# A change to a kernel

A Trainium2 kernel in raw Bass. Each change is traced through the code before it is run; then its result is given, and at the end why.

## The inputs

From the reference program:

~~~python
D_MODEL = 1024
BATCH = 1
SEQ = 512
DEPTH = 2
N_META = 16
HG_HEADS = 8
HG_KDIM = 128
HG_VDIM = 128
HG_WIDTH = HG_HEADS * HG_VDIM
HG_QK_WIDTH = HG_HEADS * HG_KDIM
CHUNK = 16
AT_HEADS = 8
AT_HEAD_DIM = 64
AT_WIDTH = AT_HEADS * 2 * AT_HEAD_DIM
MIX_WIDTH = HG_WIDTH + AT_WIDTH
Q_BLOCK = 128
ROPE_THETA = 10000.0
NORM_EPS = 1e-6
F_FLOOR = 1e-30
IN_COLS = (HG_QK_WIDTH, HG_QK_WIDTH, HG_QK_WIDTH, HG_WIDTH, HG_WIDTH,
           AT_WIDTH, AT_WIDTH, AT_WIDTH, AT_WIDTH)
IN_WIDTH = 9216
kernel_name = "hymba_hgrn2_diffattn_encoder"
_drawn_inputs = setup_inputs
def setup_inputs(seed: int = 0) -> dict:
    key = jax.random.key(seed)
    ks = jax.random.split(key, 10)
    f32 = jnp.float32
    return {
        "x": jax.random.normal(ks[0], (BATCH, SEQ, D_MODEL), f32),
        "meta_tokens": jax.random.normal(ks[1], (N_META, D_MODEL), f32),
        "norm_g": 1.0 + 0.02 * jax.random.normal(ks[2], (DEPTH, D_MODEL), f32),
        "w_in": jax.random.normal(ks[3], (DEPTH, D_MODEL, IN_WIDTH), f32) * D_MODEL ** -0.5,
        "hg_lb_logits": jax.random.normal(ks[4], (DEPTH, 2, HG_QK_WIDTH), f32),
        "hg_norm_g": 1.0 + 0.02 * jax.random.normal(ks[5], (DEPTH, HG_VDIM), f32),
        "diff_lambda": 0.1 * jax.random.normal(ks[6], (DEPTH, 4, AT_HEAD_DIM), f32),
        "diff_subln_g": 1.0 + 0.02 * jax.random.normal(ks[7], (DEPTH, 2 * AT_HEAD_DIM), f32),
        "w_out": jax.random.normal(ks[8], (DEPTH, MIX_WIDTH, D_MODEL), f32) * MIX_WIDTH ** -0.5,
        "final_norm_g": 1.0 + 0.02 * jax.random.normal(ks[9], (D_MODEL,), f32),
    }
def setup_inputs(seed=0):
    import zlib
    import numpy as np
    out = dict(_drawn_inputs(seed))
    spreads = {}
    factors = {'hg_norm_g': 4.737, 'diff_subln_g': 6.23, 'final_norm_g': 2.855}
    for name, (base, spread) in spreads.items():
        noise = np.random.default_rng([zlib.crc32(name.encode()), seed]).standard_normal(out[name].shape)
        drawn = base * np.exp(spread * noise) if base else spread * noise
        out[name] = jnp.asarray(drawn.astype(out[name].dtype))
    for name, factor in factors.items():
        out[name] = (out[name] * factor).astype(out[name].dtype)
    return out
~~~

## The kernel

This version passes the check below. Parts that the changes do not touch are left out, as marked.

~~~python
import math
from contextlib import ExitStack
import concourse.bass as bass
import numpy as np
from concourse import mybir
P = 128
DEPTH = 2
D_MODEL = 1024
N_META = 16
SEQ = 512
T = N_META + SEQ
HALF = T // 2
HG_HEADS = 8
AT_HEADS = 8
AT_HEAD_DIM = 64
HEADS = HG_HEADS + AT_HEADS
KT = D_MODEL // P
# ... lines 18 to 23 left out
LEVELS = 8
META_LEVELS = 5
HG_TILES = ("zf", "zb", "q", "v", "g")
AT_TILES = ("aq", "ak", "av", "ag")
LAST = DEPTH - 1
SCALED = ("zf", "zb", "q", "v", "g", "av", "ag")
REAL_ONLY = ("q", "g", "aq", "ag", "outA", "outB", "outC")
STAGE_USE = {"zf": 0, "zb": 1, "g": 2, "aq": 0, "ak": 1, "ag": 2}
# ... lines 32 to 38 left out
EARLY_K = KT - 1
def layer_units():
    units = []
    for c in range(HEADS):
        units += [(what, c, i, c - 1) for i, what in enumerate(HG_TILES if c < HG_HEADS else AT_TILES)]
        if c == HG_HEADS + 1:
            units += [("outA", c, j, c - 1) for j in range(OUT_TILES)]
    units += [("outB", HEADS, j, HEADS - 1) for j in range(EARLY_TILES)]
    units += [("outB", HEADS, j, HEADS) for j in range(EARLY_TILES, EARLY_TILES + 2)]
    units += [("outC", HEADS, 0, HEADS)]
    return units + [("outB", HEADS, j, HEADS) for j in range(EARLY_TILES + 2, OUT_TILES)]
UNITS = layer_units()
LAYER_UNITS = len(UNITS)
FIRST_UNIT = {c: next(i for i, u in enumerate(UNITS) if u[1] == c and u[0] != "outA") for c in range(HEADS)}
OUT_A_END = max(i for i, u in enumerate(UNITS) if u[0] == "outA") + 1
OUT_B = UNITS.index(("outB", HEADS, 0, HEADS - 1))
OUT_LATE = OUT_B + EARLY_TILES
OUT_C = OUT_LATE + 2
TILE_ORDER = (EARLY_TILES, EARLY_TILES + 1, *range(EARLY_TILES), *range(EARLY_TILES + 2, OUT_TILES))
CUT_AFTER = {OUT_C: range(EARLY_TILES + 2), OUT_C + 1: (EARLY_TILES + 2,), OUT_C + 2: (EARLY_TILES + 3,)}
TURN_KEYS = LEVELS + 1
HG_STEPS = LEVELS + 5
KF, KB, QB, QF = range(4)
TURNS = LEVELS - 1
READY = LEVELS + 1
AT_STEPS = 2 * 6 + 1
HG_FEED = (2, 3, 3, 3, 3, 3, 4, 4, 3, 3, 3, 4, 2)
AT_FEED = (3, 3, 3, 2, 2, 3, 2, 3, 2, 3, 2, 2, 2)
LAST_FEED = (3, 3, 3, 3, 2, 2, 2, 2, 2, 2, 2, 1, 1)
STACK_AFTER = {FIRST_UNIT[c] + (12 if c == HG_HEADS + 1 else 6): c - HG_HEADS for c in range(HG_HEADS, HEADS)}
def steps_of(c):
# ... lines 70 to 77 stand in the diff
def fed_units(c):
    fed = [i for i, u in enumerate(UNITS) if u[3] == c]
    return fed[0], fed[-1] + 1
def pieces_per_unit(c):
    return EARLY_K if c == HEADS - 1 else KT
def fed_pieces(c):
    first, end = fed_units(c)
    pieces = [(i, k) for i in range(first, end) for k in range(pieces_per_unit(c))]
    if c == HEADS - 1:
        late = EARLY_K - 1
        two_units = [p for p in pieces if p[0] < first + 2]
        pieces = [p for p in two_units if p[1] < late] + [p for p in two_units if p[1] == late] + \
            pieces[len(two_units):]
    return pieces
def pieces_by(c, s):
    if s < 0:
        return 0
    first, last = fed_units(c)
    pieces = (last - first) * pieces_per_unit(c)
    return round(share_fed(c, s) * pieces)
def units_after(c, s):
    earlier, now = pieces_by(c, s - 2), pieces_by(c, s - 1)
    last = {i: at for at, (i, _) in enumerate(fed_pieces(c))}
    return [i for i, at in last.items() if earlier <= at < now]
def unit_of(tile):
    return next(i for i, u in enumerate(UNITS) if u[0] == "outB" and u[2] == tile)
def short(l, what):
    return l == LAST and what in REAL_ONLY
def query_chunks(l):
    return N_CHUNKS + (l < LAST)
def before(a, full, per):
    return full * min(a, LAST * per) + (full - 1) * max(a - LAST * per, 0)
def turned(n):
    return before(n, 2, HEADS)
def gated_by(l, what, c):
    at = l * (3 * HG_HEADS + AT_HEADS)
    if what == "ag":
        return at + 3 * HG_HEADS + c - HG_HEADS + 1
# ... lines 116 to 155 stand in the diff
    f32r = mybir.dt.float32r
    i32 = mybir.dt.int32
    ALU = mybir.AluOpType
    ACT = mybir.ActivationFunctionType
    X = mybir.AxisListType.X
    N_RAW = 2
    N_CUT = 3
    ctx = ExitStack()
    with ctx:
        def sb(name, shape, dt=f32):
            return ctx.enter_context(nc.sbuf_tensor(name, shape, dt))
        def sem(name):
            return ctx.enter_context(nc.semaphore(name))
        h = sb("h", [P, KT, T])
        u_hi = sb("u_hi", [P, KT, T], f32r)
        u_lo = sb("u_lo", [P, KT, T], f32r)
        mix_hi = sb("mix_hi", [P, 8, T], f32r)
        mix_lo = sb("mix_lo", [P, 8, T], f32r)
        w_raw = sb("w_raw", [P, N_RAW, KT, P])
        w_hi = sb("w_hi", [P, N_CUT, KT, P], f32r)
        w_lo = sb("w_lo", [P, N_CUT, KT, P], f32r)
        masks = sb("masks", [P, LEVELS - 1, P], i32)
        ident = sb("ident", [P, P])
        ones = sb("ones", [P, P])
        cos_sin = sb("cos_sin", [P, 2, T])
        g_in = sb("g_in", [P, DEPTH, KT])
        g_final = sb("g_final", [P, KT])
        g_hg = sb("g_hg", [P, DEPTH])
        g_at = sb("g_at", [P, DEPTH])
# ... lines 185 to 189 left out
        stage = sb("stage", [P, 2, 2, T])
        gate_f = sb("gate_f", [P, 3, T])
# ... lines 192 to 199 left out
        q_stack = sb("q_stack", [P, 2, T], f32r)
        k_stack = sb("k_stack", [P, 2, T], f32r)
        k_low = sb("k_low", [P, 2, T], f32r)
# ... lines 203 to 242 left out
        stage_read = sem("stage_read")
# ... lines 244 to 287 left out
        stack_hi = sem("stack_hi")
        stack_lo = sem("stack_lo")
# ... lines 290 to 296 left out
        def wait_tile(eng, n, k):
# ... lines 298 to 300 left out
            elif tile < EARLY_TILES - 1:
                eng.wait_ge(last_added, (n - 1) * (EARLY_TILES - 1) + tile + 1)
            else:
                t = (n - 1) * LAYER_UNITS + (OUT_C if tile == EARLY_TILES - 1 else unit_of(tile))
                eng.wait_ge(evacuated[t % 2], evac_count(t))
        halves = (slice(0, HALF), slice(HALF, T))
        comps = (slice(0, AT_HEAD_DIM), slice(AT_HEAD_DIM, P))
# ... lines 308 to 312 left out
        def last_out(l, j):
            return pair if j % 2 == 0 else proj[(l * LAYER_UNITS + OUT_C) % 2]
# ... lines 315 to 318 left out
        def block_half(x, m, half):
            first = 0 if m < N_META else N_META
            return x[:, :, first:T].rearrange("p a (b h m) -> p a b h m", h=2, m=m)[:, :, :, half, :]
        def block_totals(a, m, half):
            n = (T if m <= N_META else SEQ) // m
            skip = 1 if m == N_META else 0
            src = gate_f[:, a, 0:T] if m == 1 else \
# ... lines 326 to 331 left out
        def tokens(l, what):
            return slice(N_META if short(l, what) else 0, T)
        def normed(n):
            return slice(N_META if n == DEPTH else 0, T)
        def normed_halves(n):
            return ((0, slice(0, SEQ), normed(n)),) if n == DEPTH else \
                tuple((b, both, keys) for b, keys in enumerate(halves))
# ... lines 339 to 342 left out
        def halves_of(c, first, m, cols_at, n):
            at = ops[:, c % 2, first, cols_at:cols_at + n]
            return bass.AP(tensor=at.tensor, offset=at.offset,
                           ap=[[8 * T, P], [2 * m, n // (2 * m)], [T + m, 2], [1, m]])
        def moved_halves(c, first, m):
            at = 0 if m < N_META else N_META
            whole = halves_of(c, first, m, at, T - at)
            part, blocks, half, one = whole.ap
            return bass.AP(tensor=whole.tensor, offset=whole.offset, ap=[part, half, blocks, one])
        def facing_totals(m, first):
            at = gate_f[:, :, 0:T] if m == 1 else totals[:, :, TOTALS_AT[m]:TOTALS]
# ... lines 354 to 356 left out
            start, stride = (skip + 1, across - 1) if first == KF else (across + skip + 1, -across - 1)
# ... lines 358 to 361 left out
        def _(sp):
            def stack_other(a):
                sp.wait_ge(stack_hi, 4 * (a + 1))
                for comp, rows in enumerate(comps):
                    sp.dma_start(k_stack[comps[1 - comp], comp, :].bitcast(f32),
                                 k_stack[rows, comp, :].bitcast(f32)).then_inc(stacked, 16)
                sp.wait_ge(stack_lo, 4 * a + 2)
                for comp, rows in enumerate(comps):
                    sp.dma_start(q_stack[comps[1 - comp], comp, :].bitcast(f32), gate_f[rows, 2, :])\
# ... lines 371 to 373 left out
            for u in range(DEPTH * LAYER_UNITS):
# ... lines 375 to 385 left out
                if u == LAYER_UNITS:
                    sp.wait_ge(stage_read, 3 * HEADS)
# ... lines 388 to 391 left out
                if u % LAYER_UNITS in STACK_AFTER:
                    stack_other(u // LAYER_UNITS * AT_HEADS + STACK_AFTER[u % LAYER_UNITS])
# ... lines 394 to 398 left out
        def _(pool):
# ... lines 400 to 407 left out
            pool.memset(k_low[:, :, :].bitcast(f32), 0.0).then_inc(pads_set, 1)
# ... lines 409 to 417 left out
            def cut_mixed(n):
                pool.wait_ge(mix_hi_ready, n + 1)
                ts = tokens(n // HEADS, "outA")
                pool.tensor_tensor(mix_lo[:, n % 8, ts], mixed_t[:, ts],
                                   mix_hi[:, n % 8, ts].bitcast(f32), ALU.subtract)\
# ... lines 423 to 431 left out
        def _(act):
# ... lines 433 to 438 left out
            def cut_high(u):
# ... lines 440 to 442 left out
                act.activation(w_hi[:, u % N_CUT, :, :], w_raw[:, u % N_RAW, :, :], ACT.Copy)\
                    .then_inc(hi_cut, 1)
            def square_h(n, k):
                wait_tile(act, n, k)
                if k >= 4:
                    act.wait_ge(h_sq_added, n * (KT - 2) + max(k - 4, 1))
                act.activation(decay[:, k % 4, normed(n)], h[:, tile_order(n)[k], normed(n)], ACT.Square)\
                    .then_inc(h_sq, 1)
            def cut_u_high(l, k):
                tile = tile_order(l)[k]
                if k == 0 and l > 0:
                    act.wait_ge(unit_done, (l - 1) * LAYER_UNITS + OUT_B)
                if k == 0 and l == 0:
                    act.wait_ge(dve_step, 1)
                wait_tile(act, l, k)
                act.activation(u_hi[:, tile, :], h[:, tile, :], ACT.Copy, scale=g_in[:, l, tile:tile + 1])\
                    .then_inc(u_hi_ready, 1)
            def root(n):
                act.wait_ge(h_sq_summed, n + 1)
                if n == DEPTH:
                    act.activation(rms_inv[:, normed(n)], pair[:, 0, 0:SEQ], ACT.Sqrt, bias=eps_count[:, :])\
                        .then_inc(root_ready, 1)
                else:
                    act.activation(two(rms_inv[:, :]), pair[:, :, both], ACT.Sqrt, bias=eps_count[:, :])\
                        .then_inc(root_ready, 1)
            def load_root_table():
                step(act.activation(warm[:, :], eps_count[:, :], ACT.Sqrt))
            def evacuate(l, i):
                what, c, j, _ = UNITS[i]
# ... lines 472 to 487 stand in the diff
                    w = step(act.activation(b, a, ACT.Sigmoid, scale=-1.0))
                    act.activation(a, a, ACT.Sigmoid).then_inc(gated, 1)
                    if t == 0:
                        act.wait_ge(bounds_ready, 1)
                    act.wait_ge(act_step, w)
                    act.activation(ops[:, c % 2, (KF, KB)[d], :], b, ACT.Copy,
                                   scale=one_minus_lb[:, l, row:row + 1]).then_inc(k_scaled, 1)
                elif what in ("g", "ag"):
                    act.wait_ge(evacuated[t % 2], evac_count(t))
                    if what == "g":
                        act.activation(a, b, ACT.Sigmoid).then_inc(gated, 1)
                    else:
                        act.activation(a, b, ACT.Tanh, scale=0.5).then_inc(gated, 1)
            def copy_v(n):
                act.wait_ge(v_turned, n + 1)
                step(act.activation(v_main[:, :, :], main[:, :].rearrange("p (c n) -> p c n", c=4), ACT.Copy))
                act.activation(v_meta[0:N_META, :], meta[0:N_META, 0:P], ACT.Copy).then_inc(v_ready, 1)
            def scale_output(n):
                act.wait_ge(o_inv_ready, n + 1)
                chunks = query_chunks(n // HEADS)
                for j in range(chunks):
                    rows = P if j < N_CHUNKS else N_META
                    ins = act.activation(o_rows[0:rows, j, :], o_rows[0:rows, j, :], ACT.Copy,
                                         scale=o_inv[0:rows, j:j + 1])
                    if j < chunks - 1:
                        step(ins)
                    else:
                        ins.then_inc(o_scaled, 1)
            def copy_diagonal(g):
                act.wait_ge(level_done, g * LEVELS + 1)
                act.activation(score[:, :, :], pair[:, 0, :].rearrange("p (c n) -> p c n", c=N_CHUNKS),
                               ACT.Copy).then_inc(level_read, 1)
            def copy_keys(g, c, lv):
# ... lines 521 to 524 left out
                if lv > 2:
                    act.wait_ge(level_done, g * LEVELS + lv - 1)
                m = 2 ** (lv - 1)
                first = 0 if m < N_META else N_META
                dst = k_level[:, lv % 2, first:T].rearrange("p (b h m) -> p b h m", h=2, m=m)
                act.activation(dst, halves_of(c, KF, m, first, T - first), ACT.Copy).then_inc(k_copied, 1)
            def copy_queries(g, c, lv):
                act.wait_ge(qk_ready, g * READY + lv + 1)
                if lv > 2:
                    act.wait_ge(level_done, g * LEVELS + lv - 1)
                m = 2 ** (lv - 1)
                first = 0 if m < N_META else N_META
                dst = q_level[:, lv % 2, first:T].rearrange("p (b h m) -> p b h m", h=2, m=m)
                act.activation(dst, halves_of(c, QB, m, first, T - first), ACT.Copy).then_inc(q_copied, 1)
            def hgrn(l, c, s):
# ... lines 540 to 550 left out
                if s == TURN_KEYS:
                    copy_v(n)
                    act.wait_ge(k_turned, 2 * g + 1)
                    act.activation(cols[:, 0:4, :], pair[:, 0, :].rearrange("p (c n) -> p c n", c=4),
                                   ACT.Copy).then_inc(k_ready, 1)
                if s == TURN_KEYS + 1:
                    act.wait_ge(k_turned, 2 * g + 2)
                    step(act.activation(cols[:, 4:7, :],
                                        pair[:, 1, 0:3 * P].rearrange("p (c n) -> p c n", c=3), ACT.Copy))
                    act.activation(cols[0:N_META, 7, :], meta[0:N_META, 0:P], ACT.Copy)\
                        .then_inc(k_ready, 1)
                if s == HG_STEPS - 1:
# ... lines 563 to 566 left out
                    ins = act.activation(o_rows[:, 0:N_CHUNKS, :],
                                         main[:, :].rearrange("p (c n) -> p c n", c=4), ACT.Copy)
                    if chunks > N_CHUNKS:
                        step(ins)
                        ins = act.activation(o_rows[0:N_META, N_CHUNKS, :], meta[0:N_META, 0:P], ACT.Copy)
# ... lines 572 to 581 left out
            def attend(l, c, s):
                n, a = l * HEADS + c, l * AT_HEADS + c - HG_HEADS
                i, comp = s // 2, s % 2
                chunks, chunks_before = query_chunks(l), before(a, 5, AT_HEADS)
                if i < chunks:
                    rows = P if i < 4 else N_META
                    if comp == 0 and i >= 2:
                        act.wait_ge(p_ready, chunks_before + i - 1)
                    act.wait_ge(max_ready, 2 * chunks_before + 2 * i + comp + 1)
                    act.activation(two(decay[0:rows, 2 * (i % 2) + comp, :]), pair[0:rows, :, both],
                                   ACT.Exp, bias=neg_max[0:rows, i % 2, comp:comp + 1],
                                   accum_out=row_sum[0:rows, i % 2, comp:comp + 1]).then_inc(exp_done, 1)
                if s == 1:
                    copy_v(n)
                if comp == 0 and 2 <= i < 2 + chunks:
                    j = i - 2
                    rows = P if j < 4 else N_META
                    if j == 0:
                        act.wait_ge(o_turned, turned(n))
                        act.wait_ge(mix_lo_ready, n)
                    act.wait_ge(pv_done, chunks_before + j + 1)
                    inv = row_inv[0:rows, j % 2, 0:1]
                    act.activation(o_rows[0:rows, j, :], meta[0:rows, 0:P], ACT.Copy, scale=inv)\
                        .then_inc(pv_read if j < chunks - 1 else o_taken, 1)
                    if j < chunks - 1:
                        act.wait_ge(pv_read, before(a, 4, AT_HEADS) + j + 1)
                    else:
                        act.wait_ge(o_taken, n + 1)
                        act.wait_ge(act_step, first_squares[0])
                    act.activation(sq[0:rows, squares(j)], o_rows[0:rows, j, :], ACT.Square,
                                   accum_out=o_sums[0:rows, j:j + 1])\
                        .then_inc(act_step if j < chunks - 1 else sq_ready, 1)
                    if j < chunks - 1:
                        own[0] += 1
                    if j == 0:
                        first_squares[0] = own[0]
                if comp == 1 and 1 <= i < 1 + chunks:
                    j = i - 1
                    rows = P if j < 4 else N_META
                    act.wait_ge(p_turned, chunks_before + j + 1)
                    step(act.activation(cols[:, 0:4, 0:rows],
                                        main[:, :].rearrange("p (c n) -> p c n", c=4)[:, :, 0:rows],
# ... lines 624 to 636 stand in the diff
                    act.wait_ge(unit_done, l * LAYER_UNITS + OUT_A_END)
                act.wait_ge(mixed, n + 1)
                ts = tokens(l, "outA")
                act.activation(mix_hi[:, c % 8, ts], mixed_t[:, ts], ACT.Copy).then_inc(mix_hi_ready, 1)
            act.wait_ge(ones_set, 4)
            act.wait_ge(pads_set, 5)
            load_root_table()
            for k in range(KT):
                cut_u_high(0, k)
                if k == 0:
                    cut_high(0)
                square_h(0, k)
            for u in range(1, N_CUT):
                cut_high(u)
            root(0)
            for l in range(DEPTH):
                if l == 0:
                    act.wait_ge(lb_max, 1)
# ... lines 655 to 669 stand in the diff
                    evacuate(l, i)
                round_mixed(l, HEADS - 1)
                act.wait_ge(act_step, own[0])
                load_root_table()
                k = 0
                for i in range(OUT_LATE, LAYER_UNITS):
                    if i < OUT_C:
                        evacuate(l, i)
                    for _ in range(EARLY_TILES if i == OUT_C else 1):
                        if l < LAST:
                            cut_u_high(l + 1, k)
                        square_h(l + 1, k)
                        k += 1
                    if i >= OUT_C:
                        evacuate(l, i)
                root(l + 1)
        @block.vector
        def _(dve):
            own = [0]
            def step(ins):
                own[0] += 1
                ins.then_inc(dve_step, 1)
                return own[0]
            def after(w):
                dve.wait_ge(dve_step, w)
            made = {}
            def prepare_exponents():
                dve.wait_ge(consts_in, 16 * 6)
                w = step(dve.tensor_tensor(lb_work[:, 2, :], lb[:, 0, :], lb[:, 1, :], ALU.max))
                after(w)
                step(dve.tensor_tensor(lb_work[:, 0, :], lb[:, 0, :], lb_work[:, 2, :], ALU.subtract))
                dve.tensor_tensor(lb_work[:, 1, :], lb[:, 1, :], lb_work[:, 2, :], ALU.subtract)\
# ... lines 702 to 707 left out
            def prepare_lower_bounds():
# ... lines 709 to 718 left out
                step(dve.tensor_tensor(lb[:, 0, :], lb_work[:, 0, :], lb_work[:, 0, :], ALU.subtract))
                w = step(dve.tensor_tensor(lb[:, 1, :], lb_work[:, 2, :], lb_work[:, 0, :], ALU.subtract))
# ... lines 721 to 725 left out
                for l in range(DEPTH):
                    init = 0.8 - 0.6 * math.exp(-0.3 * l)
                    w = step(dve.tensor_tensor(lam[:, l:l + 1], lam_sum[:, l, 0:1], lam_sum[:, l, 1:2],
                                               ALU.subtract))
# ... lines 730 to 736 left out
            def cut_low(u):
                dve.wait_ge(hi_cut, u + 1)
                dve.tensor_tensor(w_lo[:, u % N_CUT, :, :], w_raw[:, u % N_RAW, :, :],
                                  w_hi[:, u % N_CUT, :, :].bitcast(f32), ALU.subtract).then_inc(lo_cut, 1)
            def cut_after(l, units):
                for i in units:
                    if l * LAYER_UNITS + i + N_CUT < DEPTH * LAYER_UNITS:
                        cut_low(l * LAYER_UNITS + i + N_CUT)
# ... lines 745 to 754 left out
            def cut_u_low(l, k):
# ... lines 756 to 758 left out
                dve.scalar_tensor_tensor(u_lo[:, tile, :], h[:, tile, :], g_in[:, l, tile:tile + 1],
                                         u_hi[:, tile, :].bitcast(f32), ALU.mult, ALU.subtract)\
# ... lines 761 to 767 left out
            def evacuate(l, i):
                what, c, _, _ = UNITS[i]
                if what not in SCALED:
                    return
                t = l * LAYER_UNITS + i
                g = l * HG_HEADS + c
                dve.wait_ge(unit_done, t + 1)
                use = (l * HEADS + c) * 3 + STAGE_USE.get(what, 0)
                if what in ("zf", "zb", "g", "ag") and use >= 2:
                    dve.wait_ge(stage_read, use - 1)
                if what in ("zf", "zb", "g"):
                    if 2 * g + (what == "g") > 0:
                        dve.wait_ge(k_scaled, 2 * g + (what == "g"))
                    dst = stage[:, use % 2, 1 if what == "g" else 0, :]
                elif what == "ag":
                    dst = stage[:, use % 2, 1, :]
                elif what == "q":
                    if g > 0:
                        dve.wait_ge(level_done, (g - 1) * LEVELS + 1)
# ... lines 787 to 799 left out
            def follow(l, i):
                what, c, j, _ = UNITS[i]
                t = l * LAYER_UNITS + i
                n = l * HEADS + c
                if what in ("outA", "outB"):
# ... lines 805 to 809 left out
                if what in ("q", "v", "av"):
                    return
                if what == "outC":
                    for tile in range(EARLY_TILES):
                        first = l * LAYER_UNITS + unit_of(tile)
                        dve.wait_ge(evacuated[first % 2], evac_count(first))
# ... lines 816 to 824 left out
                use = n * 3 + STAGE_USE[what]
                if what in ("aq", "ak"):
# ... lines 827 to 829 left out
                if use:
                    dve.wait_ge(stage_read, use)
                ts = tokens(l, what)
                a, b = stage[:, use % 2, 0, ts], stage[:, use % 2, 1, ts]
                if what in ("zf", "zb"):
                    d = 0 if what == "zf" else 1
                    row = d * HG_HEADS + c
                    oml = one_minus_lb[:, l, row:row + 1]
                    w = step(dve.tensor_scalar(a, a, oml, lb[:, l, row:row + 1], ALU.mult, ALU.add))
                    after(w)
                    dve.tensor_scalar(gate_f[:, d, :], a, F_FLOOR, None, ALU.max)\
                        .then_inc(stage_read, 1)
                elif what == "g":
                    dve.tensor_tensor(gates[:, c % 2, ts], a, b, ALU.mult).then_inc(stage_read, 1)
                elif what == "ag":
                    dve.scalar_tensor_tensor(gates[:, c % 2, ts], a, 1.0, b, ALU.add, ALU.mult)\
                        .then_inc(stage_read, 1)
                else:
                    made["swapped"] = step(dve.stream_shuffle(b, a, [r ^ 1 for r in range(32)]))
                    after(made["swapped"])
                    step(dve.tensor_tensor(a, a, cos_sin[:, 0, ts], ALU.mult))
                    if not split_turn(c, i):
                        finish_turn(l, i)
            def finish_turn(l, i):
                what, c, _, _ = UNITS[i]
                use = (l * HEADS + c) * 3 + STAGE_USE[what]
                ts = tokens(l, what)
                a, b = stage[:, use % 2, 0, ts], stage[:, use % 2, 1, ts]
                after(made["swapped"])
                w = step(dve.tensor_tensor(b, b, cos_sin[:, 1, ts], ALU.mult))
                after(w)
# ... lines 861 to 873 stand in the diff
                dve.wait_ge(level_read, g * LEVELS + lv)
                if g == 0:
                    dve.wait_ge(masks_in, 16)
                mask = masks[:, lv - 1, :].unsqueeze(1).to_broadcast([P, N_CHUNKS, P])
                dve.copy_predicated(score[:, :, :], mask, src).then_inc(level_read, 1)
            def copy_meta_levels(g):
                dve.wait_ge(level_done, g * LEVELS + META_LEVELS)
                w = step(dve.tensor_copy(score_meta[0:N_META, 0:N_META], meta[0:N_META, 0:N_META]))
                for lv in range(1, META_LEVELS):
                    after(w)
                    ins = dve.copy_predicated(score_meta[0:N_META, 0:N_META], masks[0:N_META, lv - 1, 0:N_META],
                                              meta[0:N_META, lv * N_META:(lv + 1) * N_META])
                    if lv < META_LEVELS - 1:
                        w = step(ins)
                    else:
                        ins.then_inc(meta_read, 1)
            def total_pairs(lv):
                m = 2 ** (lv - 1)
                first = 0 if m < N_META else N_META
                n_pairs = (T - first) // (2 * m)
                out_at = TOTALS_AT[2 * m]
                if lv > 1:
                    after(made["totals"])
                made["totals"] = step(dve.tensor_tensor(
                    totals[:, :, out_at:out_at + n_pairs],
                    block_totals(slice(0, 2), m, 0), block_totals(slice(0, 2), m, 1), ALU.mult))
            def start_operands(l, c):
                g = l * HG_HEADS + c
# ... lines 902 to 904 left out
                t = l * LAYER_UNITS + FIRST_UNIT[c] + 2
                dve.wait_ge(evacuated[t % 2], evac_count(t))
                dve.wait_ge(stage_read, 3 * (l * HEADS + c) + 2)
                step(dve.tensor_tensor(ops[:, c % 2, QB, :], q_raw, gate_f[:, 1, :], ALU.mult))
                dve.tensor_tensor(ops[:, c % 2, QF, :], q_raw, gate_f[:, 0, :], ALU.mult)\
# ... lines 910 to 960 left out
            def gate_main(l, c):
# ... lines 962 to 964 left out
                dve.wait_ge(stage_read, 3 * n + 3)
# ... lines 966 to 980 left out
            def hgrn(l, c, s):
# ... lines 982 to 987 left out
                elif s == 1:
                    widen_keys(g, c, 1)
                    total_pairs(1)
                elif s <= LEVELS:
# ... lines 992 to 1000 left out
                elif s == TURN_KEYS:
                    if c > 0:
                        gate_main(l, c - 1)
                elif s == TURN_KEYS + 1:
                    chain_back(g)
                elif s == TURN_KEYS + 2:
# ... lines 1007 to 1009 left out
            def row_max(a, i, comp):
                rows = P if i < 4 else N_META
                dve.wait_ge(s_done, 2 * before(a, 5, AT_HEADS) + 2 * i + comp + 1)
                dve.tensor_reduce(neg_max[0:rows, i % 2, comp:comp + 1], pair[0:rows, :, both],
                                  axis=mybir.AxisListType.XY, op=ALU.max, negate=True)\
                    .then_inc(max_ready, 1)
            def attend(l, c, s):
                a = l * AT_HEADS + c - HG_HEADS
                i, comp = s // 2, s % 2
                chunks, chunks_before = query_chunks(l), before(a, 5, AT_HEADS)
                if i < chunks:
                    row_max(a, i, comp)
                if s == 1:
                    scale_output(l * HEADS + c - 1)
                elif s == 2:
                    gate_main(l, c - 1)
                    gate_meta(l, c - 1)
                if comp == 0 and 1 <= i < 1 + chunks:
# ... lines 1028 to 1033 left out
                                                      lam[r, l:l + 1], row_sum[r, j % 2, 0:1],
                                                      ALU.mult, ALU.mult))
                    if j >= 2:
                        dve.wait_ge(p_turned, chunks_before + j - 1)
                    after(w)
                    e0, e1 = decay[r, 2 * (j % 2), :], decay[r, 2 * (j % 2) + 1, :]
                    dve.scalar_tensor_tensor(qk_dec[r, j % 2, 0, :], e1, row_inv[r, j % 2, 1:2], e0,
                                             ALU.mult, ALU.add).then_inc(p_ready, 1)
            dve.wait_ge(gain_in, 16)
            after(step(dve.tensor_scalar(g_in[:, :, :], g_in[:, :, :], math.sqrt(D_MODEL), None, ALU.mult)))
            for k in range(KT):
                cut_u_low(0, k)
                if k == 0:
                    cut_low(0)
                if 1 <= k < KT - 1:
                    add_squares(0, k)
            prepare_exponents()
            for u in range(1, N_CUT):
                cut_low(u)
            for l in range(DEPTH):
                invert_roots(l)
                for i in range(len(HG_TILES)):
                    evacuate(l, i)
                    cut_after(l, [i])
                    if l == i == 0:
                        prepare_lower_bounds()
                    if 1 <= i <= 2:
                        follow(l, i - 1)
                    if i == 2:
# ... lines 1063 to 1069 stand in the diff
                            cut_after(l, units_cut(c, s))
# ... lines 1071 to 1081 stand in the diff
                                follow(l, i)
# ... lines 1083 to 1089 stand in the diff
                gate_main(l, HEADS - 1)
                gate_meta(l, HEADS - 1)
                for i in range(OUT_LATE, LAYER_UNITS):
                    follow(l, i)
                    if i > OUT_C:
                        add_squares(l + 1, TILE_ORDER.index(UNITS[i][2]) - 1)
                    if l < LAST:
                        for k in CUT_AFTER.get(i, ()):
                            cut_u_low(l + 1, k)
                    cut_after(l, [i])
            norm_out()
        @block.tensor
        def _(pe):
            def piece(l, i, k):
                what, c, j, _ = UNITS[i]
                t = l * LAYER_UNITS + i
                if k == 0:
                    pe.wait_ge(lo_cut, t + 1)
                    if t >= 2:
                        pe.wait_ge(evacuated[t % 2], evac_count(t - 2))
                    if what == "outA":
                        pe.wait_ge(mix_lo_ready, l * HEADS + HG_HEADS)
                if i == OUT_B or (i == OUT_LATE and k == EARLY_K):
                    pe.wait_ge(mix_lo_ready, l * HEADS + HG_HEADS + k + 1)
                last_k = (EARLY_K if OUT_B <= i < OUT_LATE else KT) - 1
                tile = k
                if i == 0:
                    tile = tile_order(l)[k]
                    pe.wait_ge(u_lo_ready, l * KT + k + 1)
                hi, lo = (mix_hi, mix_lo) if what in ("outA", "outB") else (u_hi, u_lo)
                wh, wl = w_hi[:, t % N_CUT, tile, :], w_lo[:, t % N_CUT, tile, :]
                for w, x, p in ((wh, hi, 0), (wh, lo, 1), (wl, hi, 2)):
                    for n, cols_n in enumerate((slice(N_META, T),) if short(l, what) else halves):
# ... lines 1123 to 1127 left out
            def last_piece(l, tile):
                t = l * LAYER_UNITS + OUT_C
                if tile == 0:
                    pe.wait_ge(lo_cut, t + 1)
                elif tile == 1:
# ... lines 1133 to 1136 left out
                for w, x, p in ((wh, mix_hi, 0), (wh, mix_lo, 1), (wl, mix_hi, 2)):
                    for n, cols_n in enumerate((slice(N_META, T),) if l == LAST else halves):
# ... lines 1139 to 1156 left out
            def turn_v(l, c):
                if l == 0 and c == 0:
                    pe.wait_ge(consts_in, 16 * 6)
                t = l * LAYER_UNITS + FIRST_UNIT[c] + (3 if c < HG_HEADS else 2)
# ... lines 1161 to 1166 left out
            def level(l, g, c, lv):
                if lv == 0:
                    pe.wait_ge(qk_ready, g * READY + 1)
                if lv >= 2:
                    pe.wait_ge(level_read, g * LEVELS + lv - 1)
# ... lines 1172 to 1195 left out
            def hgrn(l, c, s):
                n, g = l * HEADS + c, l * HG_HEADS + c
                if 1 <= s <= LEVELS:
# ... lines 1199 to 1203 left out
                    if s == LEVELS:
# ... lines 1205 to 1207 left out
                elif s == TURN_KEYS:
                    pe.wait_ge(k_widened, (g + 1) * TURNS)
                    pe.wait_ge(level_read, g * LEVELS + 7)
# ... lines 1211 to 1217 left out
                elif s == TURN_KEYS + 1:
                    pe.wait_ge(level_read, g * LEVELS + 8)
# ... lines 1220 to 1228 left out
                elif s == TURN_KEYS + 2:
# ... lines 1230 to 1237 left out
                elif s == HG_STEPS - 1:
# ... lines 1239 to 1256 left out
            def attend(l, c, s):
                n, a = l * HEADS + c, l * AT_HEADS + c - HG_HEADS
                i, comp = s // 2, s % 2
                chunks, chunks_before = query_chunks(l), before(a, 5, AT_HEADS)
                if s == 0:
                    pe.wait_ge(stacked, 16 * 4 * (a + 1))
                    pe.wait_ge(stack_lo, 4 * (a + 1))
                    if c == HG_HEADS:
                        pe.wait_ge(states_ready, (l + 1) * HG_HEADS)
                if i < chunks:
# ... lines 1267 to 1270 left out
                    for b, keys in enumerate(halves):
                        pe.matmul(pair[0:rows, b, both], q_stack[:, comp, cs], k_stack[:, comp, keys],
                                  start=True, stop=False)
                        ins = pe.matmul(pair[0:rows, b, both], q_stack[:, comp, cs], k_low[:, comp, keys],
# ... lines 1275 to 1282 left out
                if comp == 0 and 2 <= i < 2 + chunks:
# ... lines 1284 to 1290 left out
                if comp == 1 and 1 <= i < 1 + chunks:
# ... lines 1292 to 1295 left out
                    else:
                        pe.wait_ge(pv_read, before(a, 4, AT_HEADS) + j)
# ... lines 1298 to 1303 left out
            for l in range(DEPTH):
# ... lines 1305 to 1308 left out
                for i in range(1, len(HG_TILES)):
                    for k in range(KT):
                        piece(l, i, k)
                for c in range(HEADS):
                    for s in range(steps_of(c)):
# ... lines 1314 to 1328 left out
                for i in range(OUT_C + 1, LAYER_UNITS):
# ... lines 1330 to 1336 left out
def packed_weights(w_in, w_out):
    units = np.empty((DEPTH * LAYER_UNITS, P, KT, P), w_in.dtype)
    turn = np.arange(P).reshape(2, 2, 32).transpose(0, 2, 1).reshape(P)
    group = {"q": 0, "zf": 1, "zb": 2, "v": 3, "g": 4, "aq": 5, "ak": 6, "av": 7, "ag": 8}
    for l in range(DEPTH):
        for i, (what, c, j, _) in enumerate(UNITS):
            if what == "outC":
                tile = w_out[l][-P:].reshape(P, KT, P).transpose(1, 0, 2).reshape(D_MODEL, P)
            elif what in ("outA", "outB"):
                rows = slice(0, D_MODEL) if what == "outA" else slice(D_MODEL, 2 * D_MODEL)
                tile = w_out[l][rows, j * P:(j + 1) * P]
            else:
                at = group[what] * D_MODEL + (c % HG_HEADS) * P
                tile = w_in[l][:, at:at + P]
                if what in ("aq", "ak"):
                    tile = tile[:, turn]
            units[l * LAYER_UNITS + i] = tile.reshape(KT, P, P).transpose(1, 0, 2)
    return units
def constants():
    s, t = np.meshgrid(np.arange(P), np.arange(P), indexing="ij")
    level = np.zeros((P, P), np.int64)
    for lv in range(1, LEVELS):
        level[(s ^ t) >= 2 ** (lv - 1)] = lv
    masks = np.stack([(level == lv) for lv in range(1, LEVELS)], axis=1).astype(np.int32)
# ... lines 1361 to 1368 left out
def kernel(x, meta_tokens, norm_g, w_in, hg_lb_logits, hg_norm_g, diff_lambda, diff_subln_g,
# ... lines 1370 to 1375 left out
    tokens = np.concatenate([meta_tokens, x[0]], axis=0)
    masks, identity, rope = constants()
    arrays = {
        "x_t": tokens.T.reshape(KT, P, T).transpose(1, 0, 2),
# ... lines 1380 to 1399 left out
~~~

## The check

Each version is built for the chip and then run in the instruction-level simulator with its race detector on. The run must end, and the outputs must be finite and agree with the reference within bounds. A version can fail by a data race, a semaphore race, a deadlock, NaN or inf, wrong values, a read of memory that it has not written, or a refusal by the build. The simulator fills memory that was never written with NaN and refuses most reads of bytes that still belong to an earlier tile.

## Change 1, to the kernel above

~~~diff
--- before.py
+++ after.py
@@ -70,8 +70,10 @@
     return HG_STEPS if c < HG_HEADS else AT_STEPS
 def mix_step(c):
     return HG_STEPS - 2 if c < HG_HEADS else 3
-def stack_step(c):
-    return HG_STEPS - 2 if c < HG_HEADS else 2 * 5 - 1
+def stack_steps(c):
+    return (LEVELS, TURN_KEYS) if c < HG_HEADS else (2 * 5 - 1, 2 * 5 - 1)
+def low_steps(c):
+    return (TURN_KEYS + 1, TURN_KEYS + 2) if c < HG_HEADS else (2 * 5, 2 * 5)
 def share_fed(c, s):
     shares = HG_FEED if c < HG_HEADS else AT_FEED if c < HEADS - 1 else LAST_FEED
     return sum(shares[:s + 1]) / sum(shares)
@@ -116,40 +118,29 @@
     return at + 3 * c + STAGE_USE[what] + 1
 def units_left(c):
     return units_after(c, steps_of(c)) if c >= 0 else ()
+def landed():
+    steps = {}
+    for c in range(HEADS):
+        for s in range(steps_of(c) + 1):
+            for i in units_after(c, s):
+                steps[i] = HG_STEPS * c + s
+    return steps
+LANDED = landed()
+def late_by(c, s, steps):
+    return [i for i in LANDED if LANDED[i] + steps.get(UNITS[i][0], steps["any"]) == HG_STEPS * c + s]
+def units_taken(c, s):
+    return late_by(c, s, {"av": 1 if c > HG_HEADS else 0, "any": 0})
+def units_gated(c, s):
+    return [i for i in late_by(c, s, {"any": 1}) if UNITS[i][0] in ("zf", "zb", "g", "ag")]
 def units_cut(c, s):
-    if s == 0:
-        return units_after(c - 1, steps_of(c - 1) - 1) if c > 0 else ()
-    earlier = units_left(c - 1) if s == 1 else ()
-    return [*earlier, *(units_after(c, s - 1) if c < HEADS else ())]
+    return late_by(c, s, {"any": 1})
 def units_followed(c, s):
-    if c == HG_HEADS - 1:
-        first = fed_units(c)[0]
-        units = {TURN_KEYS - 1: [first], TURN_KEYS: [first + 1, first + 2]}.get(s, [])
-    elif c < HG_HEADS:
-        units = [*units_after(c, s - 1)] if s > 0 else []
-    elif c in (HG_HEADS, HEADS - 1):
-        units = [i for i in units_after(c, s) if UNITS[i][0] != "ag"]
-        units += [i for i in units_after(c, s - 1) if UNITS[i][0] == "ag"] if s > 0 else []
-    elif s % 2 == 1:
-        units = [*units_after(c, s - 2), *units_after(c, s - 1)]
-    else:
-        units = []
-    if s == 1 and c > 0:
-        units = [*units_not_followed(c - 1), *units]
-    return units
+    wide = c == HG_HEADS
+    return late_by(c, s, {"ak": 2 if wide else 1, "ag": 2 if wide else 3, "outA": 0, "outB": 0, "any": 2})
 def split_turn(c, i):
-    return HG_HEADS + 1 < c < HEADS and UNITS[i][0] == "ak"
+    return c == HG_HEADS or c > HG_HEADS + 1 and UNITS[i][0] == "ak"
 def turns_finished(c, s):
-    return [i for i in units_followed(c, s - 1) if split_turn(c + 1, i)] if HG_HEADS < c < HEADS - 1 and s else []
-def units_not_followed(c):
-    end = steps_of(c)
-    if c < HG_HEADS - 1:
-        late = [*units_after(c, end - 1)]
-    elif HG_HEADS < c < HEADS - 1:
-        late = [i for t in (end - 2, end - 1) for i in units_after(c, t)]
-    else:
-        late = []
-    return [*late, *units_left(c)]
+    return [i for i in units_followed(c, s - 1) if UNITS[i][0] in ("aq", "ak") and split_turn(c + 1, i)]
 def encoder_trunk(nc, x_t, w_units, norm_g, lb_logits, hg_gain, lambdas, at_gain, final_g,
                   level_masks, identity, rope, out_t):
     f32 = mybir.dt.float32
@@ -472,16 +463,20 @@
                 t = l * LAYER_UNITS + i
                 if t + N_CUT < DEPTH * LAYER_UNITS:
                     cut_high(t + N_CUT)
-                use = (l * HEADS + c) * 3 + STAGE_USE.get(what, 0)
-                a, b = (stage[:, use % 2, x, tokens(l, what)] for x in range(2))
                 if what in ("aq", "ak"):
+                    use = (l * HEADS + c) * 3 + STAGE_USE[what]
                     act.wait_ge(unit_done, t + 1)
                     if use >= 2:
                         act.wait_ge(stage_read, use - 1)
                     act.activation(rows_of(l, what, stage[:, use % 2, 0, :]), grown(l, what, proj[t % 2]), ACT.Copy,
                                    scale=AT_HEAD_DIM ** -0.5 if what == "aq" else 1.0)\
                         .then_inc(evacuated[t % 2], 1)
-                elif what in ("zf", "zb"):
+            def gate(l, i):
+                what, c, _, _ = UNITS[i]
+                t = l * LAYER_UNITS + i
+                use = (l * HEADS + c) * 3 + STAGE_USE[what]
+                a, b = (stage[:, use % 2, x, tokens(l, what)] for x in range(2))
+                if what in ("zf", "zb"):
                     d = 0 if what == "zf" else 1
                     row = d * HG_HEADS + c
                     act.wait_ge(evacuated[t % 2], evac_count(t))
@@ -624,13 +619,11 @@
                                         ACT.Copy))
                     act.activation(cols[0:N_META, 4, 0:rows], meta[0:N_META, 0:rows], ACT.Copy)\
                         .then_inc(pt_ready, 1)
-            def stack_high(l, c):
-                a = l * AT_HEADS + c - HG_HEADS
-                act.wait_ge(stage_read, 3 * (l * HEADS + c) + 2)
-                for i, stack in enumerate((q_stack, k_stack)):
-                    for comp, rows in enumerate(comps):
-                        act.activation(stack[rows, comp, :], gate_f[rows, i, :], ACT.Copy)\
-                            .then_inc(stack_hi, 1)
+            def stack_high(l, c, i):
+                act.wait_ge(stage_read, 3 * (l * HEADS + c) + i + 1)
+                for comp, rows in enumerate(comps):
+                    act.activation((q_stack, k_stack)[i][rows, comp, :], gate_f[rows, i, :], ACT.Copy)\
+                        .then_inc(stack_hi, 1)
             def round_mixed(l, c):
                 n = l * HEADS + c
                 if c >= HG_HEADS:
@@ -655,15 +648,20 @@
                     act.activation(lb_work[:, 0:2, :], lb_work[:, 0:2, :], ACT.Exp).then_inc(lb_exp, 1)
                     act.wait_ge(lb_max, 2)
                     act.activation(lam_sum[:, :, :], lam_sum[:, :, :], ACT.Exp).then_inc(lb_exp, 1)
-                for i in range(len(HG_TILES)):
+                for i, what in enumerate(HG_TILES):
                     evacuate(l, i)
+                    if what in ("zf", "zb", "g"):
+                        gate(l, i)
                 for c in range(HEADS):
                     for s in range(steps_of(c)):
                         (hgrn if c < HG_HEADS else attend)(l, c, s)
-                        if s == stack_step(c) and HG_HEADS <= c + 1 < HEADS:
-                            stack_high(l, c + 1)
+                        for i in range(2):
+                            if s == stack_steps(c)[i] and HG_HEADS <= c + 1 < HEADS:
+                                stack_high(l, c + 1, i)
                         if s == mix_step(c) and c > 0:
                             round_mixed(l, c - 1)
+                        for i in units_gated(c, s):
+                            gate(l, i)
                         for i in [*(units_left(c - 1) if s == 0 else ()), *units_after(c, s)]:
                             evacuate(l, i)
                 for i in units_left(HEADS - 1):
@@ -861,13 +859,13 @@
                 if c > HG_HEADS:
                     dve.wait_ge(stack_lo, 4 * (l * AT_HEADS + c - HG_HEADS))
                 dve.tensor_tensor(gate_f[:, 0 if what == "aq" else 1, ts], a, b, ALU.add).then_inc(stage_read, 1)
-            def stack_low(a):
-                for i, stack in enumerate((q_stack, k_stack)):
-                    for comp, rows in enumerate(comps):
-                        dve.wait_ge(stack_hi, 4 * a + 2 * i + comp + 1)
-                        low = gate_f[rows, 2, :] if i == 0 else k_low[rows, comp, :]
-                        dve.tensor_tensor(low, gate_f[rows, i, :], stack[rows, comp, :].bitcast(f32),
-                                           ALU.subtract).then_inc(stack_lo, 1)
+            def stack_low(a, i):
+                for comp, rows in enumerate(comps):
+                    dve.wait_ge(stack_hi, 4 * a + 2 * i + comp + 1)
+                    low = gate_f[rows, 2, :] if i == 0 else k_low[rows, comp, :]
+                    dve.tensor_tensor(low, gate_f[rows, i, :],
+                                      (q_stack, k_stack)[i][rows, comp, :].bitcast(f32),
+                                      ALU.subtract).then_inc(stack_lo, 1)
             def copy_level(g, lv):
                 dve.wait_ge(level_done, g * LEVELS + lv + 1)
                 src = pair[:, lv % 2, :].rearrange("p (c n) -> p c n", c=N_CHUNKS)
@@ -1063,7 +1061,7 @@
                         start_operands(l, 0)
                 for c in range(HEADS):
                     for s in range(steps_of(c)):
-                        ahead = [i for i in units_followed(c, s) if UNITS[i][0] == "outB"]
+                        ahead = [i for i in units_followed(c, s) if UNITS[i][0] in ("outA", "outB")]
                         for i in ahead:
                             follow(l, i)
                         if c == HG_HEADS:
@@ -1071,11 +1069,12 @@
                         (hgrn if c < HG_HEADS else attend)(l, c, s)
                         if c == 0 and s == 1:
                             follow(l, len(HG_TILES) - 1)
-                        if s == stack_step(c) + 1 and HG_HEADS <= c + 1 < HEADS:
-                            stack_low(l * AT_HEADS + c + 1 - HG_HEADS)
                         for i in turns_finished(c, s):
                             finish_turn(l, i)
-                        for i in [*(units_left(c - 1) if s == 0 else ()), *units_after(c, s)]:
+                        for i in range(2):
+                            if s == low_steps(c)[i] and HG_HEADS <= c + 1 < HEADS:
+                                stack_low(l * AT_HEADS + c + 1 - HG_HEADS, i)
+                        for i in units_taken(c, s):
                             evacuate(l, i)
                         for i in units_followed(c, s):
                             if i not in ahead:
@@ -1083,7 +1082,7 @@
                         if c != HG_HEADS:
                             cut_after(l, units_cut(c, s))
                 scale_output(l * HEADS + HEADS - 1)
-                for i in units_not_followed(HEADS - 1):
+                for i in units_left(HEADS - 1):
                     follow(l, i)
                 cut_after(l, units_cut(HEADS, 0))
                 cut_after(l, units_cut(HEADS, 1))
~~~

### Trace

1. Hunks in order.
 - `stack_step` becomes `stack_steps` and `low_steps`.
 - A `LANDED` table plus `late_by` now drive `units_taken`, `units_gated`, `units_cut` and `units_followed`. `split_turn` and `turns_finished` change, and `units_not_followed` goes.
 - ACT `evacuate` loses its sigmoid/tanh part to a new `gate` (`stage`, `ops`, `gated`, `k_scaled`).
 - `stack_high` handles one operand per call (`q_stack` or `k_stack`, `gate_f`, `stack_hi`). The ACT main loop calls both new forms.
 - DVE `stack_low` handles one operand per call (`gate_f[:, 2]`, `k_low`, `stack_lo`).
 - The DVE loop gets `outA` in `ahead`, finishes turns before `stack_low`, and uses the new lists. The tail uses `units_left`. No allocation changes.

2. Does `LANDED` cover each unit once?
 - `HG_STEPS = 8 + 5 = 13` and `AT_STEPS = 13`, so `13*c + s` is one step scale and `s = 13` of head c equals (c+1,0).
 - `units_after(c, 0)` is empty, since `pieces_by` of a negative step is 0, so no key is counted twice.
 - Units 0..4 are absent, and so are those from `OUT_LATE` on, which the tail loops handle. The prologue evacuates units 0..4 and now gates them, and `follow(l, 4)` stays at (0,1).

3. Landings.
 - Heads 0..6 feed 40 pieces with running counts 2,5,8,11,14,17,21,25,28,31,34,38,40. zf lands at 3, zb 6, q 8, v 11, g (c+1,0).
 - Head 7 feeds 32 pieces (2,4,6,9,11,14,17,20,22,25,27,30,32): aq 4, ak 7, av 10, ag (8,0).
 - Head 8 feeds 96 (9,18,27,33,39,48,54,63,69,78,84,90,96): aq 1, ak 2, av 3, ag 4, outA 6,6,8,9,10,11,12,(9,0).
 - Heads 9..14 feed 32: aq 3, ak 6, av 10, ag (c+1,0).

4. Can delays that depend on the current c skip or repeat a unit?
 - `wide` holds only at c = 8: ag8 (8,0)+2 = (8,2), aq9 (8,3), ak9 (8,4), ag9 (8,6). Seen from c = 9, ag9+3 would be (8,7), which is never evaluated there.
 - ak8 is (7,7)+1 and aq8 is (7,4)+2.
 - av9 is taken at (8,3), and later av at (c,11). Each unit appears once.

5. Cuts: `late_by(..., {"any": 1})` gives (c-1,12) at s = 0, the left units at s = 1, and `units_after(c, s-1)` elsewhere. `units_cut(16, 0)` and `(16, 1)` yield (15,12) and (16,0). The lists match the removed function.

6. Does ACT `gate` meet the right data?
 - zf: DVE evacuates at (c,3), ACT gates at (c,4), DVE follows at (c,5). zb goes 6, 7, 8, and g goes (c+1,0), (c+1,1), (c+1,2).
 - `gate` keeps `act.wait_ge(evacuated[t % 2], evac_count(t))`, and `gated` still rises in zf, zb, g, ag order as `gated_by` counts.
 - g shares zf's stage slot. Its evacuation waits `k_scaled` at `2*g+1` and `stage_read` at `use - 1`, so zf's last reads of both halves are finished.

7. Split turns of head 8.
 - aq8 is followed at (7,6) and finished at (7,7). ak8 is followed at (7,8) and finished at (7,9).
 - `made["swapped"]` is never overwritten between a pair, and `follow(ak8)` waits `stage_read >= 25`, which aq8's finish gives.
 - For head 9, `split_turn` is false and the turn finishes in place. For c > 9 only ak splits: (c-1,7), then (c-1,8).
 - `turns_finished(c, 0)` asks for (c-1,12), where no aq or ak is followed.

8. Is `gate_f` overwritten early?
 - aq8 writes slot 0 at (7,7). The earlier code wrote the next head's zf there at step 4 of each HGRN head, and zf now lands there at 5, so writes move later except in head 7, where step 7 is still beyond 4.
 - Slot 1 at (7,9) is beyond the old zb write at step 7.
 - aq9 at (8,3) waits `stack_lo >= 4`. Each of those increments follows a `stack_hi` wait, so ACT's copies of both slots are done.

9. Stacking, semaphores.
 - For c = 8 in layer 0, ACT at (7,8) waits `stage_read >= 25`, given by DVE at (7,7). At (7,9) it waits 26, given at the end of DVE (7,9).
 - DVE lows run at (7,11) and (7,12) on `stack_hi` 1,2 and 3,4. SP waits `stack_hi >= 4` and `stack_lo >= 2`, so q low is complete before its DMA reads `gate_f[:, 2]`.
 - For attention heads both calls are at step 9, after ACT waited for the maxima of that step and hence the last scores, so `q_stack` and `k_stack` have no live PE reader. In layer 1 the layer 0 readers are a whole HGRN phase earlier.

10. Could ACT's wait at (7,9) close a cycle? DVE (7,9) first runs `gate_main(l, 6)`. ACT has already issued `copy_v` and the first `k_ready` copy in that step, and PE's printed waits there are `k_widened` and `level_read`, both from earlier DVE work. PE's output-turning lines are left out. Nothing printed points back at ACT beyond this call.

11. SP blocking: for c = 8 the stack sits right after the load of unit `FIRST_UNIT[8] + 6`, whose weights are cut high at (8,0), after (7,12). For c = 9 the stack is at +12, cut at (8,11) against stacks at (8,9) and (8,10). For c = 10 it is (10,0) against (9,10). No cycle.

12. The tight spot is head 8.
 - ACT evacuates ak9 at (8,2) and waits `stage_read >= 27`, which needs ag8's follow. That moved from (8,1) to (8,2), behind `gate_main(l, 7)` and `gate_meta(l, 7)`.
 - PE's piece 24 (first of ag9), issued in step 2, waits for ak9's evacuation. If PE turned head 7's output only after that piece, this would be a ring.
 - The deciding PE lines are left out. DVE asks for that output at s = 2, and printed PE `attend` work for a step includes the scores `row_max` needs that same step, which suits turning before the pieces. No ring is shown.

13. outA ring.
 - Piece 48 (outA2, PE step 6) needs outA0, followed in `ahead` at (8,6). Piece 64 (step 8) needs outA2 at 8, and 72 (step 9) needs outA3 at 9.
 - Pieces 80 (step 10) and 88 (step 11) need outA4 and outA5 at 10 and 11.
 - All are followed before `attend`, earlier in the step than previously.

14. Gates: ag10 is written at (10,3) to slot 0. Its former reader `gate_main(8)` ran at (9,2), and `gate_main(10)` at (11,2) comes after. ag15 is gated at (15,1) and followed at (15,3), before the final `gate_main`. The tail's `units_left(15)` equals the old list.

15. Weighing: index lists, counters and buffer lifetimes all close. The riskiest new ordering is ag8's follow at (8,2), with the unseen PE lines as residual deadlock risk. The riskiest new access is aq9's write of `gate_f[:, 0]`, closed by `dve.wait_ge(stack_lo, 4 * (l * AT_HEADS + c - HG_HEADS))`. The forecast is a pass.

Verdict before the run: it passes the check (chance of passing: 77 in 100).

### Result

The version passed the check. It also gave the right result on a Trainium2 chip.

## Why change 1 passed

A near version deadlocked:

~~~text
DeadlockException: Deadlock detected!
simulate(): machine quiescent with 50 timeline(s) still parked — deadlock:
  core 0 I-11534: parked on SemWait { wait: SyncWait { sync_type: semaphore, id: 121, ant_name: Some("evacuated1"), wait_mode: sem_ge_imm, wait_value: Some(23), wait_reg: None }, receive_overhead_ns: 29 }
  core 0 I-11
~~~

From that version to this one:

~~~diff
--- before.py
+++ after.py
@@ -136,5 +136,6 @@
     return late_by(c, s, {"any": 1})
 def units_followed(c, s):
-    return late_by(c, s, {"aq": 1 if c == HG_HEADS else 2, "ak": 1, "ag": 3, "outA": 0, "outB": 0, "any": 2})
+    wide = c == HG_HEADS
+    return late_by(c, s, {"ak": 2 if wide else 1, "ag": 2 if wide else 3, "outA": 0, "outB": 0, "any": 2})
 def split_turn(c, i):
     return c == HG_HEADS or c > HG_HEADS + 1 and UNITS[i][0] == "ak"
~~~

The place that could most easily have broken is head 8, where ag8, aq9 and ak9 use the stage slots in turn. `stage_read` rises three times per head, so 26 follows ak8 and 27 needs `follow` of ag8.

In the near version `"ag": 3` puts that follow at (8,3), while aq9, landed at (8,1), is followed at (8,2). The use number of aq9 is 27, so `dve.wait_ge(stage_read, use)` stops DVE at 26, ahead of the only instruction that would raise it. ACT's evacuation of ak9 (use 28) also waits for 27 through `act.wait_ge(stage_read, use - 1)`.

The message's `evacuated1` wait for 23 is likely PE's first piece of ag9, unit 47, waiting for ak9, unit 45, the 23rd odd unit. That assumes one increment per unit, since `evac_count` is not printed.

The present line, with `wide`, follows ag8 at (8,2), aq9 at (8,3) and ak9 at (8,4), in the order of their use numbers. PE's step-2 scores stand before that step's pieces in the order the simulator's pass supports. The deciding rule comes from the code: an in-order queue cannot wait for a count that only its own later instruction gives.

The trace in hindsight. The forecast was right. Step 12 decided it: it named the ak9 evacuation, the count 27 and ag8's follow. It did not test that aq9's own follow also waits for 27; step 4 lists the order that satisfies it.

Step 9 is false in "DVE lows run at (7,11) and (7,12)". `TURN_KEYS` is 9, so `low_steps` gives (7,10) and (7,11). Step 11 carries the slip in "after (7,12)"; the last low is at (7,11), and its conclusion stands. Step 9 also says that ACT waits at step 9 for that step's maxima; in layer 1 `query_chunks` gives 4, so the last maxima are those of step 7, and the conclusion stands. Step 10 credits `level_read` to DVE alone, but ACT's `copy_diagonal` also raises it once per HGRN head.

Steps 10 and 12 rested on left-out PE lines. The pass settles both: no ring forms through output turning or through ACT's wait at (7,9). The landing tables of step 3 and the outA steps of step 13 recount correctly.

To carry over. When a change moves per-unit steps in a hand-scheduled kernel, list each queue's operations on a shared counter in issue order, and check that every wait's count is reached by instructions not behind it on the same queue or behind an engine it blocks.
